# A change to a kernel

A Trainium2 kernel in raw Bass. Each change is traced through the code before it is run; then its result is given, and at the end why.

## The inputs

From the reference program:

~~~python
D_MODEL = 1024
BATCH = 1
SEQ = 512
DEPTH = 2
N_MEM = 256
EPS = 1e-6
MLA_HEADS = 8
MLA_Q_RANK = 384
MLA_KV_RANK = 256
MLA_NOPE = 64
MLA_ROPE = 32
MLA_V = 64
ROPE_BASE = 10000.0
Q_BLOCK = 128
HG_HEADS = 4
HG_KEY = 128
HG_VAL = 128
HG_CHUNK = 64
HG_KW = HG_HEADS * HG_KEY
HG_VW = HG_HEADS * HG_VAL
GM_GROUPS = 4
GM_GROUP_CH = 128
GM_CHUNK = 128
GM_WIDTH = GM_GROUPS * GM_GROUP_CH
X_HEADS = 4
X_HEAD_DIM = D_MODEL // X_HEADS
D_FF = -(-8 * D_MODEL // (3 * 256)) * 256
IN_SIZES = (MLA_Q_RANK, MLA_KV_RANK, MLA_ROPE,
            HG_KW, HG_KW, HG_VW, HG_VW,
            2 * GM_WIDTH,
            3 * D_MODEL)
IN_WIDTH = sum(IN_SIZES)
kernel_name = "hybrid_mla_hgrn2_gmlp_block"
_drawn_inputs = setup_inputs
def setup_inputs(seed: int = 0) -> dict:
    key = jax.random.key(seed)
    ks = iter(jax.random.split(key, 40))
    f32 = jnp.float32
    def w(shape, fan_in):
        return jax.random.normal(next(ks), shape, f32) * fan_in ** -0.5
    def gain(shape):
        return 1.0 + 0.05 * jax.random.normal(next(ks), shape, f32)
    L = DEPTH
    x = jax.random.normal(next(ks), (BATCH, SEQ, D_MODEL), f32)
    mem = jax.random.normal(next(ks), (BATCH, N_MEM, D_MODEL), f32)
    offset = jax.random.randint(next(ks), (BATCH, 1), 0, 1024, dtype=jnp.int32)
    positions = offset + jnp.arange(SEQ, dtype=jnp.int32)[None, :]
    return {
        "x": x, "mem": mem, "positions": positions,
        "mix_norm": gain((L, D_MODEL)),
        "w_in": w((L, D_MODEL, IN_WIDTH), D_MODEL),
        "mla_q_norm": gain((L, MLA_Q_RANK)),
        "mla_w_uq": w((L, MLA_Q_RANK, MLA_HEADS * (MLA_NOPE + MLA_ROPE)), MLA_Q_RANK),
        "mla_kv_norm": gain((L, MLA_KV_RANK)),
        "mla_w_ukv": w((L, MLA_KV_RANK, MLA_HEADS * (MLA_NOPE + MLA_V)), MLA_KV_RANK),
        "hg_lower_bounds": 0.5 * jax.random.normal(next(ks), (L, HG_KW), f32),
        "hg_head_norm": gain((L, HG_VAL)),
        "gm_ln_g": gain((L, GM_WIDTH)),
        "gm_ln_b": 0.02 * jax.random.normal(next(ks), (L, GM_WIDTH), f32),
        "gm_w_s": w((L, GM_GROUPS, GM_CHUNK, GM_CHUNK), GM_CHUNK),
        "gm_b_s": 1.0 + 0.02 * jax.random.normal(next(ks), (L, GM_GROUPS, GM_CHUNK), f32),
        "w_branch_a": w((L, MLA_HEADS * MLA_V, D_MODEL), MLA_HEADS * MLA_V),
        "w_branch_b": w((L, HG_VW, D_MODEL), HG_VW),
        "w_branch_c": w((L, GM_WIDTH, D_MODEL), GM_WIDTH),
        "w_mix_out": w((L, D_MODEL, D_MODEL), D_MODEL),
        "xa_norm": gain((L, D_MODEL)),
        "mem_norm": gain((L, D_MODEL)),
        "xa_w_q": w((L, D_MODEL, D_MODEL), D_MODEL),
        "xa_w_kv": w((L, D_MODEL, 2 * D_MODEL), D_MODEL),
        "xa_w_o": w((L, D_MODEL, D_MODEL), D_MODEL),
        "ffn_norm": gain((L, D_MODEL)),
        "ffn_w_in": w((L, D_MODEL, 2 * D_FF), D_MODEL),
        "ffn_w_out": w((L, D_FF, D_MODEL), D_FF),
        "final_norm": gain((D_MODEL,)),
    }
def setup_inputs(seed=0):
    import zlib
    import numpy as np
    out = dict(_drawn_inputs(seed))
    spreads = {}
    factors = {'mla_q_norm': 8.0,
     'mla_kv_norm': 6.441,
     'hg_lower_bounds': 12.187,
     'gm_ln_g': 3.35,
     'gm_ln_b': 8.0,
     'gm_b_s': 6.175,
     'xa_norm': 8.0,
     'mem_norm': 5.479}
    for name, (base, spread) in spreads.items():
        noise = np.random.default_rng([zlib.crc32(name.encode()), seed]).standard_normal(out[name].shape)
        drawn = base * np.exp(spread * noise) if base else spread * noise
        out[name] = __import__('jax').numpy.asarray(drawn.astype(out[name].dtype))
    for name, factor in factors.items():
        out[name] = (out[name] * factor).astype(out[name].dtype)
    return out
~~~

## The kernel

This version passes the check below. Parts that the changes do not touch are left out, as marked.

~~~python
from contextlib import ExitStack
import numpy as np
import concourse.bass as bass
from concourse import mybir
F32 = mybir.dt.float32
F32R = mybir.dt.float32r
BF16 = mybir.dt.bfloat16
I32 = mybir.dt.int32
ALU = mybir.AluOpType
ACT = mybir.ActivationFunctionType
AX = mybir.AxisListType
P = 128
DM, T, L, NM = 1024, 512, 2, 256
EPS = 1e-6
KT = DM // P
TT = T // P
QR, KVR, NOPE, ROPE, VD, HA = 384, 256, 64, 32, 64, 8
HG, CH = 4, 32
NCH = T // CH
XH, XD = 4, 256
FF = 2816
FT = FF // P
O_CQ, O_CKV = 0, QR
O_KR = O_CKV + KVR
O_HQ = O_KR + ROPE
O_HF, O_HI, O_HG = O_HQ + 512, O_HQ + 1024, O_HQ + 1536
O_GU = O_HQ + 2048
O_GV = O_GU + 512
O_GATE = O_GV + 512
NEG = -1e30
VECS = [("mix_norm", 8, L), ("final_norm", 8, 1), ("xa_norm", 8, L), ("mem_norm", 8, L), ("ffn_norm", 8, L), ("mla_q_norm", 3, L),
        ("mla_kv_norm", 2, L), ("hg_head_norm", 1, L), ("gm_ln_g", 4, L), ("gm_ln_b", 4, L),
        ("hg_lower_bounds", 4, L)]
VROW, VCUR, VN = {}, {}, {}
# ... lines 35 to 39 left out
VROWS, VCOLS = _r, _c
LEVELS = [16, 8, 4, 2, 1]
NL = len(LEVELS)
CUM, SUF = NL, NL + 1
C_ID, C_TRI, C_IDB, C_NEGB, C_SEG = 0, P, 2 * P, 5 * P // 2, 3 * P
C_MASK = C_SEG
C_FREQ = C_MASK + (NL + 1) * CH
CCOLS = C_FREQ + 2
TABLES = 4
# ... lines 49 to 65 left out
PART_OF = [(3,), (0, 1), (2,)]
PARTS = 3 * HA // 4
def part(s):
    return s // 3, PART_OF[s % 3]
def key_blocks(blocks):
    return [(kb, [i for i in blocks if i >= kb]) for kb in range(max(blocks) + 1)]
# ... lines 72 to 104 left out
PLAN = plan()
READERS_PLAN = list(PLAN)
# ... lines 107 to 109 left out
UNITS = [s[1:] for s in PLAN if s[0] == "u"]
UNIT_AT = {s: n for n, s in enumerate(UNITS)}
NU = len(UNITS)
FO_KT = [8, 8, 6]
GATES = [u for u in UNITS if u[0][:5] == "gate_"]
GATE_AT = {u: i for i, u in enumerate(GATES)}
Y_OF = [("y_" + u[0][-1], u[1]) for u in GATES]
NS, NR = 4, 3
LEFT_OUT = UNIT_AT[("y_b", 3)]
PLACE = [n + (n >= LEFT_OUT) for n in range(NU)]
assert (NU + 1) % NS == 0 and (NU + 1) % NR == 0
def user(place):
    return place - (place >= LEFT_OUT)
TOKEN_MAJOR = ("gv", "hi")
PRODUCTS = {"qn": 2, "qr": 2, "kn": 4, "v": TT}
TRANSFERS = {"qn": QR // P, "qr": QR // P, "kn": KVR // P, "v": KVR // P}
def last_of(name, j):
    return ("u", name, j * PRODUCTS[name] + PRODUCTS[name] - 1) if name in PRODUCTS else ("u", name, j)
# ... lines 128 to 143 left out
def build(nc, a, out, known):
# ... lines 145 to 148 left out
    with ExitStack() as ctx:
        sems = {}
        def sem(name):
            if name not in sems:
                sems[name] = ctx.enter_context(nc.semaphore(name))
            return sems[name]
        for e in ("tensor", "vector", "scalar", "gpsimd"):
            sem(e + "_done")
        def did(engine, *step):
            count[engine] = count.get(engine, 0) + 1
            counted["mark"][(at_layer[0], step)] = (engine, count[engine])
            return sem(engine + "_done"), 1
        def found(l, step):
            for k in ((l, step), (None, step)) if l is not None else ((None, step), (L - 1, step)):
                if k in mark:
                    return mark[k]
            return "tensor", 1
        def after(l, *step):
            engine, n = found(l, step)
            return sem(engine + "_done"), n
        def last_of_these(l, steps):
            return after(l, *max(steps, key=lambda x: found(l, x)[1]))
        def own(l, engine):
            return sem(engine + "_done"), count[engine]
        def earlier(l, engine):
            return sem(engine + "_done"), begun.get((l, engine), 1)
        def starts(engine):
            at_layer[0] = None
            count[engine] = 0
        def each_layer(engine):
            for l in range(L):
                at_layer[0] = l
                counted["begun"][(l, engine)] = count[engine]
                yield l
        def ends(engine):
            at_layer[0] = None
        TILE = 2048
        start = (nc.sbuf_base + 31) // 32 * 32
        def at(name, tile, shape, dt=F32):
            return nc.alloc_sbuf_tensor_at(name, shape, dt, offset=start + int(tile * TILE))
        xT = at("xT", 0, [P, KT, T])
# ... lines 190 to 192 left out
        wH = at("wH", 30, [P, NS, 1024], F32R)
        wL = at("wL", 38, [P, NS, 1024], F32R)
# ... lines 195 to 215 left out
        RA, RB, RC = B0 + 8, B0 + 16, B0 + 24
# ... lines 217 to 225 left out
        W = RC + 8
# ... lines 227 to 255 left out
        cqH = at("cqH", W + 6, [P, 3, T], F32R)
        cqL = at("cqL", W + 9, [P, 3, T], F32R)
        ckH = at("ckH", W + 12, [P, 2, T], F32R)
        ckL = at("ckL", W + 14, [P, 2, T], F32R)
        mv = at("mv", W, [P, TT, HA * VD])
        qr = at("qr", W + 4, [P, 2, T])
        qn = at("qn", W + 16, [P, 4, T])
        kn = at("kn", W + 20, [P, 4, T])
        qt = at("qt", W + 20, [P, 2, T])
        mp = at("mp", W + 6, [P, 2, 4, T])
        mpt = at("mpt", RC + 4, [P, 4, T])
        ssm = at("ssm", 48, [P, 2, 4, 8])
        ckv = at("ckv", W + 18, [P, 2, T])
        krt, krs = at("krt", 46, [P, T]), at("krs", 47, [P, T])
        kro = sqs
        fm = at("fm", RC + 4, [P, 2, T])
        oaH = at("oaH", RA, [P, 4, T], F32R)
        oaL = at("oaL", RA + 4, [P, 4, T], F32R)
        mgH = at("mgH", RB, [P, 8, T], F32R)
        mgL = at("mgL", W, [P, 8, T], F32R)
        mt = at("mt", W + 16, [P, 2, DM])
        mH = at("mH", W + 8, [P, KT, NM], F32R)
        mL = at("mL", W + 12, [P, KT, NM], F32R)
        xkH = at("xkH", W + 20, [P, KT, NM], F32R)
        xkL = at("xkL", W + 16, [P, KT, NM], F32R)
        mem_sq = at("mem_sq", W + 20, [P, DM])
        xvH = at("xvH", RB, [P, 2, DM], F32R)
        xvL = at("xvL", RB + 4, [P, 2, DM], F32R)
        xq = at("xq", W + 6, [P, 2, T])
        xqH = at("xqH", RA, [P, KT, T], F32R)
        xqL = at("xqL", RC, [P, KT, T], F32R)
        xoH = at("xoH", W, [P, KT, T], F32R)
        xoL = at("xoL", RA, [P, KT, T], F32R)
        xp = at("xp", B0, [P, 2, 4, NM])
        xptH = at("xptH", B0 + 4, [P, 2, 2, T], F32R)
        fH = at("fH", B0, [P, FT, T], F32R)
        fL = at("fL", W, [P, FT, T], F32R)
        pos = at("pos", W + 22, [P, T], I32)
        ang = at("ang", RB, [P, T])
        red, kk = at("red", RB + 1, [P, T]), at("turns", W + 21, [P, T])
        rows = at("rows", W, [P, P])
        lbw = at("lbw", W + 0.25, [P, 8, L * 4])
        xin = at("xin", RA, [P, TT, DM])
        otok = at("otok", W, [P, TT, DM])
        PS = ctx.enter_context(nc.psum_tensor("PS", [P, 8, 512], F32))
        X_BANK = [0, 1, 6, 0, 1, 7, 6, 0]
        def bank(*step):
            return PS[:, bank_of.get((at_layer[0], step), 0), :]
        def heads_of(t, s):
            quad, blocks = part(s)
            return t[:, 2 * quad:2 * quad + 2, blocks[0] * P:(blocks[-1] + 1) * P]
        def col(name, j=0):
            return cur[:, VCUR[name] + j:VCUR[name] + j + 1]
        block = ctx.enter_context(nc.Block())
        def low_done(l, n):
            return sem("weights_low"), l * NU + (n + 1 + NR)
        def high_done(l, n):
            return sem("weights_high"), l * NU + (n + 1)
        def next_splits(l, n):
            places = [PLACE[n] + NS] + ([PLACE[n] + 1 + NS] if PLACE[n] + 1 == LEFT_OUT else [])
            after_it = [(l, q) if q <= NU else (l + 1, q - NU - 1) for q in places if q != LEFT_OUT]
            return [(ll, user(q)) for ll, q in after_it if ll < L]
        X_BY = ["scalar", "vector"] * (KT // 2)
        def x_copied(kt):
            return sem("x_by_" + X_BY[kt]), kt // 2 + 1
        def source(l, name, j):
            def cols(w, lo, n, k0=0, kt=None):
                rows_ = w.shape[1] if kt is None else kt * P
                return w[bass.ds(l, 1), k0:k0 + rows_, lo:lo + n].rearrange("o (k p) n -> p (o k) n", p=P)
# ... lines 325 to 350 left out
        def quarter(n):
            c = slice(n * DM // 4, (n + 1) * DM // 4)
            return xin[:, :, c], a["x"][0].rearrange("(i p) d -> p i d", p=P)[:, :, c]
        def stored(i, c0, c1):
            return out[0, i * P:(i + 1) * P, c0:c1], otok[:, i, c0:c1]
        def mixer_tables(queue, l):
            queue.dma_start(gws[:], a["gm_w_s"][l:l + 1].rearrange("o g t s -> t (o g) s")).then_inc(sem("gws_in"), 16)
            queue.dma_start(gbs[:].rearrange("p g t -> p (g t)"),
                            a["gm_b_s"].rearrange("l g t -> l (g t)")[l:l + 1, :].broadcast_to([P, T])).then_inc(sem("gbs_in"), 16)
            queue.dma_start(mask[:].rearrange("p n t -> p (n t)"), a["consts"][:, C_MASK:C_MASK + (NL + 1) * CH]).then_inc(sem("mask_in"), 16)
        def transfers(n):
            return TRANSFERS.get(UNITS[n][0], 1)
        def weights_of(n, t, slots, b=0):
            kt, m = shape_of(*UNITS[n])
            t = t[:, PLACE[n] % slots, :]
            if UNITS[n][0] in ("qn", "kn"):
                t = t[:, 0:kt * m]
                return t.rearrange("p (f e b c) -> p b f e c" if slots == NR else "p (f b e c) -> p b f e c", e=2, b=2, c=NOPE)[:, b]
            if UNITS[n][0] != "kr":
                return t[:, 0:kt * m]
            if slots == NR:
                return t[:, 0:KT * ROPE].rearrange("p (k o c) -> p k o c", o=1, c=ROPE).broadcast_to([P, KT, 2, ROPE])
            return t[:, 0:kt * m].rearrange("p (k a g c) -> p k a g c", a=2, g=2, c=ROPE)[:, :, b]
# ... lines 374 to 424 left out
        def raw_in(l, n):
            s = PLACE[n] % NR
            same = [q for q in range(NU) if PLACE[q] % NR == s]
            return sem(f"raw_in{s}"), l * 16 * sum(map(transfers, same)) + 16 * sum(transfers(q) for q in same if q <= n)
        @block.gpsimd
        def _(pool):
            starts("gpsimd")
            nc.gpsimd.memset(ones[:], 1.0).then_inc(*did("gpsimd", "ones_set"))
            ends("gpsimd")
        @block.tensor
        def _(pe):
# ... lines 436 to 440 left out
            def reader_done(l, step):
                return x_copied(step[1]) if step[0] == "x_copied" else after(l, *step)
            def take(l, step, reader, keep=False, held=None):
                b = 7 if keep else turn[0] % 7
                turn[0] += not keep
                if readers[b] and held is not None:
                    held.append(readers[b])
                elif readers[b]:
                    pe.wait_ge(*reader_done(*readers[b]))
                readers[b] = (l, reader)
                counted["bank"][(at_layer[0], step)] = b
                return PS[:, b, :]
            def last_of_each(l, held):
                for e in ("scalar", "vector"):
                    steps = [x for x in held if found(*x)[0] == e]
                    if steps:
                        ll, step = max(steps, key=lambda x: found(*x)[1])
                        pe.wait_ge(*after(ll, *step))
            def busy(n):
                for _ in range(n):
                    nc.tensor.matmul(PS[:, 7, 0:P], ones[:], ones[:], start=True, stop=True)
            def sum_of_squares(l, o, *step):
                pe.wait_ge(*after(l, "sum_lo", *step))
                nc.tensor.matmul(o, onesR[:], sumH[:], start=True, stop=False)
                nc.tensor.matmul(o, onesR[:], sumL[:], start=False, stop=True).then_inc(*did("tensor", *step))
            pe.wait_ge(*after(None, "ones_set"))
            busy(9)
            pe.wait_ge(sem("ident_in"), 16)
            def x_transposed(kt, b):
                if kt % 2 == 0:
                    pe.wait_ge(sem(f"x_in{kt // 2}"), 16)
                for i in range(TT):
                    last = nc.tensor.transpose(PS[:, b, i * P:(i + 1) * P], xin[:, i, kt * P:(kt + 1) * P], ident[:])
                last.then_inc(sem("x_turned"), 1)
# ... lines 475 to 479 left out
            BEGUN = {"xo": KT // 2, "y_a": 2}
            def unit(l, name, j, begin=False):
# ... lines 482 to 487 left out
                else:
                    pe.wait_ge(*low_done(l, n))
                def product(o, xh, xl, first=True, last=True, key=None, k0=0, ks=None):
                    for k in ks or range(kts):
                        if key:
                            pe.wait_ge(*after(l, *key(k)))
                        w0, w1 = wH[:, s, k * m:(k + 1) * m], wL[:, s, k * m:(k + 1) * m]
                        nc.tensor.matmul(o, w0, xh(k0 + k), start=(first and k == 0), stop=False)
                        nc.tensor.matmul(o, w0, xl(k0 + k), start=False, stop=False)
                        ins = nc.tensor.matmul(o, w1, xh(k0 + k), start=False, stop=(last and k == kts - 1))
                    return ins
                def in_two(xh, xl, key):
                    if begin:
                        return product(take(l, me, ("ev", name, j)), xh, xl, key=key, ks=range(BEGUN[name]))
                    return product(PS[:, counted["bank"][(l, me)], :], xh, xl, key=key, ks=range(BEGUN[name], kts))
# ... lines 503 to 519 left out
                elif name in TOKEN_MAJOR:
                    if j == 0:
                        tm_banks[:] = [take(l, (name, i), (name + "_ev", i)) for i in range(TT)]
                    if first:
# ... lines 524 to 532 left out
                        for i in range(TT):
                            for k in range(kts):
                                ins = nc.tensor.matmul(tm_banks[i], hH[:, k, i * P:(i + 1) * P], wL[:, s, k * m:(k + 1) * m], start=False, stop=False)
                        ins.then_inc(*did("tensor", *me))
                        for kt in range(4, KT):
                            if kt >= 6:
# ... lines 539 to 541 left out
                    if name == "gv":
                        pe.wait_ge(sem("mix_h_ready"), l * KT + kts * (j + 1))
                    passes = [((hH, wH), (hL, wH), (hH, wL))]
                    for q, some in enumerate(passes):
                        if q:
                            pe.wait_ge(*low_done(l, n))
                        for i in range(TT):
# ... lines 549 to 552 left out
                            if j == 3 and i < TT - 1:
                                ins.then_inc(*did("tensor", name + "_t", i))
                    ins.then_inc(*(did("tensor", *me)))
                    return
                elif name in ("y_a", "y_b", "y_c"):
# ... lines 558 to 571 left out
                            nc.tensor.matmul(o, w0, xl[:, k, :], start=False, stop=False)
                            ins = nc.tensor.matmul(o, w1, xh[:, k, :], start=False, stop=(k == kts - 1))
                        ins.then_inc(*did("tensor", *out_))
                    return
                elif name == "v":
                    for i in range(TT):
                        o = take(l, ("u", name, i), ("ev", name, i))
                        for k in range(kts):
                            xh, xl = ckH[:, k, i * P:(i + 1) * P], ckL[:, k, i * P:(i + 1) * P]
                            w0, w1 = wH[:, s, k * m:(k + 1) * m], wL[:, s, k * m:(k + 1) * m]
                            nc.tensor.matmul(o, xh, w0, start=(k == 0), stop=False)
                            nc.tensor.matmul(o, xh, w1, start=False, stop=False)
                            ins = nc.tensor.matmul(o, xl, w0, start=False, stop=(k == kts - 1))
                        if i < TT - 1:
                            ins.then_inc(*did("tensor", "u", name, i))
                    ins.then_inc(*did("tensor", "u", name, TT - 1))
                    return
                elif name == "mix":
                    key = (lambda k: ("mg_lo", k)) if j == 0 else None
                    ins = product(take(l, me, ("ev", name, j)), tile(mgH), tile(mgL), key=key)
                elif name == "xk":
                    key = (lambda k: ("m_lo", k)) if j == 0 else None
                    ins = product(take(l, me, ("ev", name, j))[:, 0:NM], tile(mH), tile(mL), key=key)
                elif name == "xv":
                    if j % 4 == 0:
                        xv_banks[:] = [take(l, ("xv", j // 4, i), ("ev", "xv", j // 4, i)) for i in range(2)]
                    for i in range(2):
                        for k in range(kts):
                            kk_ = (j % 4) * 2 + k
                            xh, xl = mH[:, kk_, i * P:(i + 1) * P], mL[:, kk_, i * P:(i + 1) * P]
                            w0, w1 = wH[:, s, k * m:(k + 1) * m], wL[:, s, k * m:(k + 1) * m]
                            nc.tensor.matmul(xv_banks[i], xh, w0, start=(kk_ == 0), stop=False)
                            nc.tensor.matmul(xv_banks[i], xh, w1, start=False, stop=False)
                            ins = nc.tensor.matmul(xv_banks[i], xl, w0, start=False, stop=(kk_ == KT - 1))
                elif name == "xo":
                    key = (lambda k: ("xo_lo", k)) if j == 0 else None
                    ins = in_two(tile(xoH), tile(xoL), key) if j < 2 else product(take(l, me, ("ev", name, j)), tile(xoH), tile(xoL), key=key)
                else:
                    m_, third = j // 3, j % 3
                    if third == 0:
                        fo_bank[:] = [take(l, ("fo", m_), ("ev", "fo", m_))]
                    key = (lambda k: ("f_lo", k + sum(FO_KT[:third]))) if m_ == 0 else None
                    ins = product(fo_bank[0], tile(fH), tile(fL), first=(third == 0), last=(third == 2),
                                  key=key, k0=sum(FO_KT[:third]))
                if not begin:
                    ins.then_inc(*did("tensor", *me))
            xv_banks, fo_bank, tm_banks = [None, None], [None], [None] * TT
            for l in each_layer("tensor"):
                for step in PLAN:
# ... lines 621 to 647 left out
                    elif kind == "gm_sum":
                        o = take(l, ("gm_sum",), ("gb", 3))
                        pe.wait_ge(*after(l, "gwT", 3))
                        nc.tensor.matmul(o, ones[:], gwT[:].rearrange("p g t -> p (g t)"), start=True, stop=True).then_inc(*did("tensor", "gm_sum"))
                    elif kind == "gm_mix":
                        for g in range(4):
# ... lines 654 to 862 left out
        def _(act):
            starts("scalar")
            act.dma_start(ident[:], a["consts"][:, C_ID:C_ID + P]).then_inc(sem("ident_in"), 16)
            def high(l, which, j, gain_):
                nc.scalar.activation(hH[:, j, :], xT[:, j, :], ACT.Copy, scale=gain_).then_inc(*did("scalar", "h_hi", which, j))
            def square_of(l, which, j):
                nc.scalar.activation(sqs[:] if j == 0 else sq[:, j % 2, :], xT[:, j, :], ACT.Square)\
                    .then_inc(*did("scalar", "sq", which, j))
            def x_in(kt):
                act.wait_ge(sem("x_turned"), kt + 1)
                nc.scalar.activation(xT[:, kt, :], PS[:, X_BANK[kt], :], ACT.Copy).then_inc(sem("x_by_scalar"), 1)
            def high_in(kt):
                act.wait_ge(*x_copied(kt))
                if kt == 0:
                    act.wait_ge(*after(None, "vecs"))
                high(None, "start", kt, vecs[:, VROW["mix_norm"] + kt:VROW["mix_norm"] + kt + 1])
            def split(l, n):
                act.wait_ge(*raw_in(l, n))
                if PLACE[n] >= NS:
                    nm, j = UNITS[user(PLACE[n] - NS)]
                    act.wait_ge(*after(l, *last_of(nm, j)))
                elif l:
                    act.wait_ge(*after(l - 1, "u", *UNITS[user(PLACE[n] - NS + NU + 1)]))
                if UNITS[n][0] in ("qn", "kn"):
                    nc.scalar.activation(weights_of(n, wH, NS, 1), weights_of(n, raw, NR, 1), ACT.Copy)
                nc.scalar.activation(weights_of(n, wH, NS), weights_of(n, raw, NR), ACT.Copy).then_inc(sem("weights_high"), 1)
            def residual(l, j, which, last_unit):
                act.wait_ge(*after(l, "ev", last_unit, j))
                if which != "mix" or j < 2:
                    high(l, which, j, col({"mix": "mix_norm", "xa": "xa_norm", "ffn": "ffn_norm"}[which], j))
                if j >= 3:
                    act.wait_ge(*after(l, "sqs", which, j - 2))
                square_of(l, which, j)
            def sum_high(l, total, *step):
                act.wait_ge(*after(l, *total))
                nc.scalar.activation(sumH[:], sqs[:], ACT.Copy).then_inc(*did("scalar", "sum_hi", *step))
            def root(l, which):
                sum_high(l, ("sqs", which), "nrm", which)
                act.wait_ge(*after(l, "nrm", which))
                nc.scalar.activation(rh[:], bank("nrm", which), ACT.Sqrt, scale=1.0 / DM, bias=EPS).then_inc(*did("scalar", "std", which))
# ... lines 903 to 907 left out
            for l in each_layer("scalar"):
# ... lines 909 to 932 left out
                for step in READERS_PLAN:
                    kind = step[0]
                    if kind == "u":
# ... lines 936 to 944 left out
                        elif name in TOKEN_MAJOR:
                            if j == 3:
                                for i in range(TT):
                                    act.wait_ge(*after(l, *((name + "_t", i) if i < TT - 1 else me)))
                                    if name == "gv":
                                        if i == 0:
# ... lines 951 to 953 left out
                                    else:
                                        nc.scalar.activation(hvt[i][:], bank("hi", i), ACT.Copy, scale=rmt[:, i:i + 1]).then_inc(*did("scalar", "hi_ev", i))
                        elif name in ("hq", "hg"):
                            act.wait_ge(*after(l, "sc", name, j))
# ... lines 958 to 963 left out
                        elif name in ("cq", "ckv"):
# ... lines 965 to 969 left out
                                s_ = ytmp[:] if j == 0 else csq[:]
                                if j == 0:
                                    act.wait_ge(*after(l, "norm_q_sum"))
                                    act.wait_ge(*after(l, "ev", "y_c", 7))
                            nc.scalar.activation(s_, src, ACT.Square).then_inc(*did("scalar", "ev", name, j))
                            if (name, j) == ("cq", 2):
                                sum_high(l, ("norm_q_sum",), "norm_q")
                            if name == "ckv":
                                nc.scalar.activation(ckH[:, j, :], src, ACT.Copy, scale=col("mla_kv_norm", j)).then_inc(*did("scalar", "ckv_hi", j))
                        elif name == "kr":
                            act.wait_ge(*after(l, "sc", name, j))
                            for to, of in ((0, P // 2), (P // 2, 0)):
                                act.dma_start(krs[to:to + P // 2, :], krt[of:of + P // 2, :]).then_inc(sem("kr_swapped"), 16)
                        elif name == "v":
                            for i in range(TT):
                                act.wait_ge(*after(l, "u", name, i))
                                if i == 0:
                                    act.wait_ge(*after(l, "rkt_r"))
                                nc.scalar.activation(mv[:, i, :], bank("u", name, i), ACT.Copy, scale=rkt[:, i:i + 1]).then_inc(*did("scalar", "ev", name, i))
                        elif name == "xk":
                            act.wait_ge(*after(l, *me))
                            nc.scalar.activation(xkH[:, j, :], bank(*me)[:, 0:NM], ACT.Copy).then_inc(*did("scalar", "xk_hi", j))
                        elif name == "xv":
                            if j % 4 == 3:
                                act.wait_ge(*after(l, *me))
                                if j == 3:
                                    act.wait_ge(*after(l, "u", "mix", 7))
                                for i in range(2):
                                    nc.scalar.activation(xvH[:, i, (j // 4) * 512:(j // 4 + 1) * 512], bank("xv", j // 4, i), ACT.Copy)\
                                        .then_inc(*did("scalar", "xv_hi", j // 4, i))
                            for ll, q in next_splits(l, n):
                                split(ll, q)
                        elif name == "xq":
                            act.wait_ge(*after(l, "sc", "xq", j))
                            nc.scalar.activation(xqH[:, j, :], xq[:, j % 2, :], ACT.Copy).then_inc(*did("scalar", "xq_hi", j))
                        elif name == "fg":
                            act.wait_ge(*after(l, "sc", name, j))
                            nc.scalar.activation(gate[:, j % 2, :], gate[:, j % 2, :], ACT.Silu).then_inc(*did("scalar", "ev", name, j))
                        elif name == "mix":
                            residual(l, j, "xa", "mix")
                        elif name == "xo":
                            residual(l, j, "ffn", "xo")
                        elif name == "fo" and j % 3 == 2 and j // 3 < KT - 1:
# ... lines 1013 to 1016 left out
                    elif kind == "spread":
                        act.wait_ge(*after(l, "spread"))
                        nc.scalar.activation(rh[:], bank("spread"), ACT.Copy).then_inc(*did("scalar", "rh", "mix"))
                    elif kind == "norm":
                        root(l, step[1])
# ... lines 1022 to 1060 left out
                    elif kind == "gm_mix":
                        for g in range(4):
                            act.wait_ge(*after(l, "gc", g))
                            nc.scalar.activation(gcH[:, g, :], gu[:, g, :], ACT.Copy).then_inc(*did("scalar", "gc_hi", g))
                    elif kind == "hg_b":
                        h = step[1]
# ... lines 1067 to 1071 left out
                    elif kind == "hg_suft":
                        h = step[1]
                        act.wait_ge(*after(l, "hg_suft", h))
                        if h:
                            act.wait_ge(*after(l, "hg_state", h - 1))
                        nc.scalar.activation(suft[:].rearrange("p i c -> p (i c)"), bank("hg_suft", h), ACT.Copy).then_inc(*did("scalar", "suft", h))
                    elif kind == "hg_out":
                        h = step[1]
# ... lines 1080 to 1089 left out
                    elif kind == "hg_ob":
                        h = step[1]
                        act.wait_ge(*after(l, "o_t", h))
                        nc.scalar.activation(obH[:, h, :], onrm[:], ACT.Copy).then_inc(*did("scalar", "ob_hi", h))
                    elif kind == "cq_split":
                        act.wait_ge(*after(l, "hg_out", HG - 1))
                        for k in range(QR // P):
                            nc.scalar.activation(cqH[:, k, :], cq[k][:], ACT.Copy, scale=col("mla_q_norm", k)).then_inc(*did("scalar", "cq_hi", k))
                    elif kind == "norm_q":
                        act.wait_ge(*after(l, kind))
# ... lines 1100 to 1104 left out
                    elif kind == "rkv":
                        act.wait_ge(*after(l, "rkv_b"))
                        act.wait_ge(*after(l, "norm_q_sum"))
                        nc.scalar.activation(rkv[:], bank("rkv"), ACT.Copy).then_inc(*did("scalar", "rkv"))
                    elif kind == "mla_s":
                        s = step[1]
# ... lines 1111 to 1121 left out
                    elif kind == "mla_t":
# ... lines 1123 to 1127 left out
                        for q in (0, 1):
                            nc.scalar.activation(mpt[:, q, 0:n], bank("mla_t", s, q)[:, 0:n], ACT.Copy).then_inc(*did("scalar", "pt", s, q))
                    elif kind == "mla_v":
                        s = step[1]
                        act.wait_ge(*after(l, "mla_v", s))
                        dst, src = heads_of(oaH, s), bank("mla_v", s)
                        nc.scalar.activation(dst, src[:, 0:2 * dst.shape[-1]].rearrange("p (c t) -> p c t", c=2), ACT.Copy).then_inc(*did("scalar", "oa_hi", s))
                        if s == PARTS - 1:
                            act.dma_start(mt[:], a["mem"][0].rearrange("(i p) d -> p i d", p=P)).then_inc(sem("mem_in"), 16)
# ... lines 1137 to 1157 left out
                    elif kind == "x_t":
# ... lines 1159 to 1161 left out
                        for kb in range(2):
                            act.wait_ge(*after(l, "x_t", h, kb))
                            nc.scalar.activation(xptH[:, h % 2, kb, :], bank("x_t", h, kb), ACT.Copy).then_inc(*did("scalar", "xpt_hi", h, kb))
                    elif kind == "x_v":
                        h = step[1]
# ... lines 1167 to 1180 left out
                act.wait_ge(*after(None, "ev", "fo", kt) if kt >= 2 else (sem("mix_h_ready"), L * KT + kt + 1))
# ... lines 1182 to 1196 left out
        def _(dve):
            starts("vector")
            V = nc.vector
# ... lines 1200 to 1206 left out
            def low_x(l, which, j, hi, gain_):
                dve.wait_ge(*after(l, "h_hi", hi, j))
                V.scalar_tensor_tensor(out=hL[:, j, :], in0=xT[:, j, :], scalar=gain_, in1=hH[:, j, :].bitcast(F32),
                                       op0=ALU.mult, op1=ALU.subtract)\
                    .then_inc(*((sem("mix_h_ready"), 1) if which == "mix" else did("vector", "h_lo", which, j)))
            def add_square(l, which, j, sq_of, last=False):
                if j < 1:
                    return
                dve.wait_ge(*after(l, "sq", sq_of, j))
                dve.wait_ge(*own(l, "vector"))
                V.tensor_tensor(sqs[:], sqs[:], sq[:, j % 2, :], ALU.add).then_inc(
                    *(did("vector", "sqs", which) if last else did("vector", "sqs", which, j)))
            def x_in(kt):
                dve.wait_ge(sem("x_turned"), kt + 1)
                V.tensor_copy(xT[:, kt, :], PS[:, X_BANK[kt], :]).then_inc(sem("x_by_vector"), 1)
            def low_in(kt):
                low_x(None, "mix", kt, "start", vecs[:, VROW["mix_norm"] + kt:VROW["mix_norm"] + kt + 1])
# ... lines 1224 to 1226 left out
            def residual(l, name, j, which, step):
                dve.wait_ge(*after(l, *step))
                V.tensor_tensor(xT[:, j, :], xT[:, j, :], bank(*step) if name != "fo" else bank("fo", j), ALU.add)\
                    .then_inc(*did("vector", "ev", name, j))
                g = {"mix": "mix_norm", "xa": "xa_norm", "ffn": "ffn_norm"}[which]
                for k in ([j - 1] if j and name != "fo" else []) + ([KT - 1] if j == KT - 1 and which != "mix" else []):
                    low_x(l, which, k, which, col(g, k))
                    add_square(l, which, k, which, last=(k == KT - 1))
            def normed(l, me, dst, src, scale):
                V.tensor_tensor(dst, src, scale, ALU.mult).then_inc(*did("vector", *me))
            def low(l, dst, src, hi, waits, *step):
                dve.wait_ge(*after(l, *waits))
                V.tensor_tensor(dst, src, hi.bitcast(F32), ALU.subtract).then_inc(*did("vector", *step))
            def sum_low(l, *step):
                low(l, sumL[:], sqs[:], sumH[:], ("sum_hi",) + step, "sum_lo", *step)
# ... lines 1242 to 1261 left out
            def weight_low(l, n):
                dve.wait_ge(*high_done(l, n))
                if UNITS[n][0] in ("qn", "kn"):
                    V.tensor_tensor(weights_of(n, wL, NS, 1), weights_of(n, raw, NR, 1), weights_of(n, wH, NS, 1).bitcast(F32), ALU.subtract)
                low_at = weights_of(n, wH, NS, 1) if UNITS[n][0] == "kr" else weights_of(n, wL, NS)
                V.tensor_tensor(low_at, weights_of(n, raw, NR), weights_of(n, wH, NS).bitcast(F32), ALU.subtract)\
                    .then_inc(sem("weights_low"), 1)
            for l in each_layer("vector"):
# ... lines 1270 to 1283 left out
                for step in READERS_PLAN:
# ... lines 1285 to 1293 left out
                    elif kind == "lb" and l == 0:
                        R = VROW["hg_lower_bounds"]
# ... lines 1296 to 1448 left out
                    elif kind == "hg_attn":
# ... lines 1450 to 1459 left out
                        dve.wait_ge(*own(l, "vector"))
                        V.tensor_reduce(attn[:, half], mprod[:].rearrange("p i n t -> p i t n"), AX.X, ALU.add).then_inc(*did("vector", "attn", h, half))
                    elif kind == "hg_state":
                        h = step[1]
                        dve.wait_ge(*after(l, "hg_state", h))
                        for c in range(NCH - 1):
# ... lines 1466 to 1469 left out
                            else:
                                dve.wait_ge(*own(l, "vector"))
                                V.scalar_tensor_tensor(out=st[:, c + 1, :], in0=st[:, c, :], scalar=eb[:, c // 8, c % 8:c % 8 + 1], in1=u,
                                                       op0=ALU.mult, op1=ALU.add).then_inc(*did("vector", *nm))
                    elif kind == "hg_rs":
                        h = step[1]
# ... lines 1476 to 1501 left out
                    elif kind in ("kr_rot", "q_rot"):
# ... lines 1503 to 1506 left out
                        if kind == "kr_rot":
                            dve.wait_ge(sem("kr_swapped"), l * 32 + 32)
                            V.tensor_tensor(krt[:], krt[:], krs[:], ALU.add).then_inc(*did("vector", "kr_sum"))
                        dve.wait_ge(*own(l, "vector"))
                        V.tensor_tensor(dst, src, cosT[:], ALU.mult).then_inc(*did("vector", "rc", *done))
# ... lines 1512 to 1514 left out
                        dve.wait_ge(*own(l, "vector"))
                        V.tensor_tensor(dst, dst, spare[:], ALU.add).then_inc(*did("vector", *done))
                    elif kind == "mem_1":
                        dve.wait_ge(*after(l, "m_std"))
# ... lines 1519 to 1522 left out
                    elif kind == "mem":
                        for k in range(KT):
                            if k % 2 == 0:
                                dve.wait_ge(*after(l, "m_hi", k + 1))
                            V.scalar_tensor_tensor(out=mL[:, k, :], in0=bank("m_t", k // 2)[:, (k % 2) * NM:(k % 2 + 1) * NM],
                                                   scalar=col("mem_norm", k), in1=mH[:, k, :].bitcast(F32),
                                                   op0=ALU.mult, op1=ALU.subtract).then_inc(*did("vector", "m_lo", k))
                    elif kind == "mla_s":
                        s = step[1]
# ... lines 1532 to 1591 left out
                    elif kind == "u":
# ... lines 1593 to 1598 left out
                        elif name == "hf":
                            dve.wait_ge(*after(l, *step))
                            if j == 0:
                                dve.wait_ge(*after(l, "rh", "mix"))
                            dve.wait_ge(*own(l, "vector"))
                            normed(l, ("sc", name, j), t2[:], b, rh[:])
                        elif name in ("hq", "hg"):
                            dve.wait_ge(*after(l, *step))
                            dve.wait_ge(*own(l, "vector"))
                            normed(l, ("sc", name, j), (hq if name == "hq" else hsg)[:, j % 2, :], b, rh[:])
                        elif name[:5] == "gate_":
                            i = GATE_AT[(name, j)]
                            dve.wait_ge(*after(l, *step))
                            dve.wait_ge(*own(l, "vector"))
                            normed(l, ("sc", name, j), gate[:, i % 2, :], b, rh[:])
                        elif name == "xq":
                            dve.wait_ge(*after(l, *step))
                            dve.wait_ge(*own(l, "vector"))
                            normed(l, ("sc", name, j), xq[:, j % 2, :], b, rh[:])
                            low(l, xqL[:, j, :], xq[:, j % 2, :], xqH[:, j, :], ("xq_hi", j), "xq_lo", j)
                        elif name == "xk":
                            low(l, xkL[:, j, :], b[:, 0:NM], xkH[:, j, :], ("xk_hi", j), "ev", "xk", j)
                        elif name == "xv":
                            if j % 4 == 3:
                                for i in range(2):
                                    c = slice((j // 4) * 512, (j // 4 + 1) * 512)
                                    low(l, xvL[:, i, c], bank("xv", j // 4, i), xvH[:, i, c], ("xv_hi", j // 4, i), "ev", "xv", j // 4, i)
                        elif name == "fg":
                            dve.wait_ge(*after(l, *step))
                            dve.wait_ge(*own(l, "vector"))
                            normed(l, ("sc", name, j), gate[:, j % 2, :], b, rh[:])
                        elif name == "kr":
                            dve.wait_ge(*after(l, *step))
                            dve.wait_ge(*own(l, "vector"))
                            normed(l, ("sc", name, j), krt[:], b, rh[:])
                        elif name in ("qn", "qr", "kn"):
                            if name == "kn":
                                dve.wait_ge(*after(l, "rkv"))
                            dve.wait_ge(*own(l, "vector"))
                            for g in range(j * PRODUCTS[name], (j + 1) * PRODUCTS[name]):
                                dve.wait_ge(*after(l, "u", name, g))
                                dst = {"qn": qn, "qr": qt, "kn": kn}[name][:, g, :]
                                normed(l, ("ev", name, g), dst, bank("u", name, g), (rkv if name == "kn" else rstd)[:])
                        elif name[:2] == "y_":
# ... lines 1643 to 1646 left out
                            dst = acc[:, j, :] if name == "y_c" else ytmp[:]
                            V.scalar_tensor_tensor(out=dst, in0=gate[:, i % 2, :], scalar=1.0, in1=b, op0=ALU.add, op1=ALU.mult).then_inc(*did("vector", "ev", name, j))
                            if name != "y_c":
                                dve.wait_ge(*own(l, "vector"))
                                V.tensor_tensor(acc[:, j, :], acc[:, j, :], ytmp[:], ALU.add).then_inc(*did("vector", "acc", name, j))
                            if name == "y_a":
                                for k in ([j - 1] if j else []) + ([7] if j == 7 else []):
# ... lines 1654 to 1656 left out
                        elif name in ("cq", "ckv"):
# ... lines 1658 to 1661 left out
                            if j:
                                s_, t, m_ = (sqs[:], sq[:, j % 2, :], 2) if name == "cq" else (ytmp[:], csq[:], 1)
                                dve.wait_ge(*after(l, "ev", name, j))
                                dve.wait_ge(*own(l, "vector"))
                                V.tensor_tensor(s_, s_, t, ALU.add).then_inc(
                                    *(did("vector", "norm_" + name[1:] + "_sum") if j == m_ else did("vector", "nq", j)))
                                if (name, j) == ("cq", 2):
# ... lines 1669 to 1704 left out
def kernel(**inputs):
# ... lines 1706 to 1711 left out
    for _ in range(3):
        nc = bacc.Bacc("TRN2", target_bir_lowering=False, num_devices=1, dynamic_dma_scratch_size=1024)
        a = {name: nc.dram_tensor("in_" + name, v.shape, mybir.dt.from_np(v.dtype), kind="ExternalInput").ap()
             for name, v in arrays.items()}
        out = nc.dram_tensor("out", (1, T, DM), F32, kind="ExternalOutput").ap()
# ... lines 1717 to 1720 left out
~~~

## The check

Each version is built for the chip and then run in the instruction-level simulator with its race detector on. The run must end, and the outputs must be finite and agree with the reference within bounds. A version can fail by a data race, a semaphore race, a deadlock, NaN or inf, wrong values, a read of memory that it has not written, or a refusal by the build. The simulator fills memory that was never written with NaN and refuses most reads of bytes that still belong to an earlier tile.

## Change 1, to the kernel above

~~~diff
--- before.py
+++ after.py
@@ -276,6 +276,8 @@
         mt = at("mt", W + 16, [P, 2, DM])
         mH = at("mH", W + 8, [P, KT, NM], F32R)
         mL = at("mL", W + 12, [P, KT, NM], F32R)
+        mHL = at("mHL", W + 8, [P, 2, KT, NM], F32R)
+        xks = at("xks", 46, [P, 2, NM])
         xkH = at("xkH", W + 20, [P, KT, NM], F32R)
         xkL = at("xkL", W + 16, [P, KT, NM], F32R)
         mem_sq = at("mem_sq", W + 20, [P, DM])
@@ -590,8 +592,12 @@
                     key = (lambda k: ("mg_lo", k)) if j == 0 else None
                     ins = product(take(l, me, ("ev", name, j)), tile(mgH), tile(mgL), key=key)
                 elif name == "xk":
-                    key = (lambda k: ("m_lo", k)) if j == 0 else None
-                    ins = product(take(l, me, ("ev", name, j))[:, 0:NM], tile(mH), tile(mL), key=key)
+                    o = take(l, me, ("ev", name, j))
+                    for k in range(kts):
+                        if j == 0:
+                            pe.wait_ge(*after(l, "m_lo", k))
+                        nc.tensor.matmul(o.rearrange("p (a n) -> p a n", a=2), wH[:, s, k * m:(k + 1) * m], mHL[:, :, k, :], start=(k == 0), stop=(k == kts - 1), skip_group_check=True)
+                        ins = nc.tensor.matmul(o[:, 0:NM], wL[:, s, k * m:(k + 1) * m], mH[:, k, :], start=False, stop=(k == kts - 1), skip_group_check=True)
                 elif name == "xv":
                     if j % 4 == 0:
                         xv_banks[:] = [take(l, ("xv", j // 4, i), ("ev", "xv", j // 4, i)) for i in range(2)]
@@ -988,7 +994,9 @@
                                 nc.scalar.activation(mv[:, i, :], bank("u", name, i), ACT.Copy, scale=rkt[:, i:i + 1]).then_inc(*did("scalar", "ev", name, i))
                         elif name == "xk":
                             act.wait_ge(*after(l, *me))
-                            nc.scalar.activation(xkH[:, j, :], bank(*me)[:, 0:NM], ACT.Copy).then_inc(*did("scalar", "xk_hi", j))
+                            nc.scalar.activation(xks[:, j % 2, :], bank(*me)[:, NM:2 * NM], ACT.Copy).then_inc(*did("scalar", "xk_rest", j))
+                            act.wait_ge(*after(l, "xk_sum", j))
+                            nc.scalar.activation(xkH[:, j, :], xks[:, j % 2, :], ACT.Copy).then_inc(*did("scalar", "xk_hi", j))
                         elif name == "xv":
                             if j % 4 == 3:
                                 act.wait_ge(*after(l, *me))
@@ -1617,7 +1625,9 @@
                             normed(l, ("sc", name, j), xq[:, j % 2, :], b, rh[:])
                             low(l, xqL[:, j, :], xq[:, j % 2, :], xqH[:, j, :], ("xq_hi", j), "xq_lo", j)
                         elif name == "xk":
-                            low(l, xkL[:, j, :], b[:, 0:NM], xkH[:, j, :], ("xk_hi", j), "ev", "xk", j)
+                            dve.wait_ge(*after(l, "xk_rest", j))
+                            V.tensor_tensor(xks[:, j % 2, :], xks[:, j % 2, :], b[:, 0:NM], ALU.add).then_inc(*did("vector", "xk_sum", j))
+                            low(l, xkL[:, j, :], xks[:, j % 2, :], xkH[:, j, :], ("xk_hi", j), "ev", "xk", j)
                         elif name == "xv":
                             if j % 4 == 3:
                                 for i in range(2):
~~~

### Trace

1. The hunks in order.
 - Hunk 1 adds two fixed-address tensors. `mHL` is at `W + 8`, [P, 2, KT, NM], F32R. `xks` is at tile 46, [P, 2, NM], fp32.
 - Hunk 2 (tensor, `xk`) replaces `product` with two matmuls per k. One writes all 512 columns of the taken bank from `mHL[:, :, k, :]`; the other writes columns 0:256 from `mH` with `wL`.
 - Hunk 3 (scalar, `xk`) copies bank columns 256:512 to `xks[:, j % 2]` ("xk_rest"), waits for "xk_sum", and makes `xkH` from `xks`.
 - Hunk 4 (vector, `xk`) waits for "xk_rest", adds columns 0:256 in place ("xk_sum"), and makes `xkL` from `xks`.

2. Does `mHL` name the same bytes as `mH` and `mL`? `mH` is 8 x 256 x 4 = 8192 bytes, four tiles, W+8 to W+12. `mL` begins at W+12. `mHL` has a stride of 8192 bytes over its second dimension, so `mHL[:, 0, k, :]` is `mH[:, k, :]` and `mHL[:, 1, k, :]` is `mL[:, k, :]`. Its end is W+16, where `mt` begins. Nothing new is occupied. The step between the two parts lies inside a partition's row, which is how the Trainium skill's SBUF page says later dimensions are walked.

3. Are those bytes written before the first read? At j = 0 the tensor engine waits for `("m_lo", k)` before each k. The vector's "mem" step writes `mL[:, k, :]` with that mark, after `dve.wait_ge(*after(l, "m_hi", k + 1))` at even k. For k = 0 this covers m_hi 1, and so k = 0 and 1. For k = 6 it covers m_hi 7, and so 6 and 7. Both halves are complete at each read. For j = 1 to 7 the earlier waits on the tensor queue cover everything.

4. Matmul shapes: the stationary is `wH[:, s, k * m:(k + 1) * m]`. `xkH[:, j, :]` takes the whole 128-partition result, so m = 128. Moving is [P, 2, 256] = 512 elements, and the output view is [P, 2, 256] of fp32, exactly 2048 bytes or one bank. That is within the one-bank output limit and the 512 moving limit. Both operands are F32R.

5. Accumulation: could the half-width matmul disturb the wide group? At k = 0, `start=True` clears the bits of the bank and overwrites all 512 columns, setting their bits. Then `wL * mH` with `start=False` adds in columns 0:256. At k = 4 both matmuls add. At k = 7 the wide one has `stop=True` and the narrow one still adds afterwards. The Trainium skill's PSUM page says `last_mm` has no effect on the bits, so the add is sound. No second `start=True` enters the bank. The result is wH·mH + wL·mH in the left half and wH·mL in the right half. Those are the same three products `product` formed; only the final addition moves to the vector engine. `skip_group_check=True` is passed on both; whether the builder takes the keyword is not visible in the printed lines.

6. Which event frees the bank? `take` registers `("ev", "xk", j)` as reader. That mark is on the vector's `low`, later than "xk_sum", which itself waits for "xk_rest". Both reads of the bank are therefore finished when the next taker passes. The scalar read of columns 256:512 and the vector read of 0:256 share a bank. Do they coincide? `dve.wait_ge(*after(l, "xk_rest", j))` stands before the vector read and the scalar's next access is to SBUF, so they cannot.

7. Next the handshake over `xks`, with j = 0: scalar writes slot 0; vector adds into slot 0 after xk_rest 0; scalar reads it after xk_sum 0; vector's `low` waits for `xk_hi` 0, which followed xk_sum 0. So the vector's own write to read is ordered through semaphores and does not rely on the queue. The in-place add reads each element at the address it writes.

8. Slot reuse: j = 2 writes slot 0. Is `low` of j = 0 finished? Scalar passed xk_sum 1 before reaching xk_rest 2. The vector counter includes the increment of `("ev", "xk", 0)` before that of xk_sum 1, so the value requires it. The skill gives VectorE as strict FIFO. The same holds at j = 7 against 5. Scalar's read in xk_hi 0 is before low 0, hence also closed. The layer change has far more waits between.

9. Does tile 46 hold something live? Printed `krt` is exactly there, 2048 bytes, the size of `xks` (2 x 256 x 4). `krs` at 47 and the end of `wL` at 38 + 8 = 46 are untouched. `krt` is written by the `kr` unit, read by the two swap DMAs, and read and added to in place by kr_rot. The DMAs are waited for through "kr_swapped" by the vector. The mem work follows the last mla_v, where `mt` is loaded, and attention needs the rotated key first. Scalar's xk_rest 0 waits for tensor xk 0, which waits for vector m_lo marks, later on the vector queue than kr_rot. In layer 1, the `krt` write is on the vector queue after its last `xks` access and behind `dve.wait_ge(*own(l, "vector"))`, and scalar's last read (xk_hi 7) was waited for by `low` 7. Another tensor declared at 46 in lines 195 to 215 cannot be excluded: those lines are left out.

10. Deadlock: scalar now waits for vector inside an `xk` step. Vector waits for xk_rest, which needs only the tensor engine, so the pair itself has no cycle. Weight splitting could close one: vector's `weight_low` waits for `high_done`, which scalar's `split` raises. If scalar split after its wait while vector took the low part first, both would stand still. The printed `xv` branch has its own split loop and `xk` has none, so the `xk` splits lie in left-out lines 936 to 944, which precede the branch. They would thus be issued before the xk_sum wait. `xq`, with scalar waiting for `("sc", "xq", j)`, has the same dependency shape. The vector position of `weight_low` is not printed, but with scalar splitting first either position is free of a cycle.

11. Are the new marks resolvable? `did` records "xk_rest" on scalar and "xk_sum" on vector per layer. The build repeats three times with known marks, and counts do not depend on the values waited for. Bank assignment is unchanged, with one `take` per `xk` as before.

12. Values: `xks` holds the fp32 sum; `xkH` is its F32R rounding and `xkL` the remainder, as before from PSUM. The biased source of error would be a lost term, and step 5 found none.

13. Weighing: no fault follows from the printed lines. The riskiest new access is scalar's write of `xks[:, 0, :]` over `krt`. It is closed by the tensor's `pe.wait_ge(*after(l, "m_lo", k))` behind kr_rot on the vector queue. Residual doubt lies with a hidden tenant of tile 46 and the hidden place of the weight splits. The forecast is a pass.

Verdict before the run: it passes the check (chance of passing: 80 in 100).

### Result

The version read memory that it had not written, or went out of bounds.

~~~text
RuntimeError: Attempt to read data for sbuf tensor mHL_145 (id: 102) accessed memory that's potentially conflicting with
  - mH_143 (line 188, 
~~~

## Trying a fix

The message, cut after `mH_143 (line 188,`, says that a read through tensor `mHL_145` meets memory conflicting with `mH_143`. Three separate `at` calls declare `mH`, `mL` and `mHL`. The vector's "mem" step writes `mL[:, k, :]`; the scalar writes of `mH` are left out, but likely use that name. The tensor engine then waits for `("m_lo", k)` and reads `mHL[:, :, k, :]`. Address and order are right, yet nothing was ever written through `mHL`, so the bytes belong to other tensors. The added read through `mHL` set this off. A repair must give writers and readers one owner. Making `mH` and `mL` views of `mHL` covers every use, the `xv` reads and left-out ones included. `xks` is written and read under its own name.

~~~diff
--- before.py
+++ after.py
@@ -275,7 +275,6 @@
         mgL = at("mgL", W, [P, 8, T], F32R)
         mt = at("mt", W + 16, [P, 2, DM])
-        mH = at("mH", W + 8, [P, KT, NM], F32R)
-        mL = at("mL", W + 12, [P, KT, NM], F32R)
         mHL = at("mHL", W + 8, [P, 2, KT, NM], F32R)
+        mH, mL = mHL[:, 0, :, :], mHL[:, 1, :, :]
         xks = at("xks", 46, [P, 2, NM])
         xkH = at("xkH", W + 20, [P, KT, NM], F32R)
~~~

All accesses now name one tensor at the same addresses, so the wide read meets bytes that its own tensor's writes supplied. No byte, count or wait changes. The views keep the shape [P, KT, NM], and slicing a slice already occurs in `weights_of`. Risks are a left-out use that needs a tensor rather than a view, and a later fault hidden by this stop, such as the unseen place of the weight splits. A pass is expected. Chance of passing: 84 in 100.

The patched version passed the check.

The run confirms that one owner for both halves satisfies the check; the patched version was not run on a chip. Addresses, instructions and waits are the same, so the patch only quiets the check, and it gives up nothing of the change. Writing both halves through `mHL` alone would leave the reads through `mH` and `mL`, in the narrow matmul, in `xv` and in the vector's "mem" step, with the same fault, so every access would have to be renamed; the scalar writes lie in left-out lines, and the cause's word on their name is an inference, marked likely.

## Why change 1 failed

The deciding rule is the check's: it "refuses most reads of bytes that still belong to an earlier tile". Ownership goes by allocated tensor, not by address. The added declaration alone is not the fault: the passing kernel already declares tensors over one another, such as `qn` and `mt` at `W + 16`. The read through `mHL` is what was refused. Before the change, `product` read each half under the name it was written by.

On a chip, the matmul would read the bytes just written, ordered by the `("m_lo", k)` waits. Only the checker objects; a chip run is not shown. The repair satisfies the ownership rule by naming and moves no data.

The trace in hindsight. Step 13's "no fault follows from the printed lines" is false, and so is its forecast. Step 3 stopped short. It asked "Are those bytes written before the first read?" and its answer holds for addresses and waits, but it never asked under which name the bytes were written. Step 2 took the aliasing as harmless with "Nothing new is occupied."

The printed code was enough: `V.scalar_tensor_tensor(out=mL[:, k, :], ...)` is printed, the diff adds no write to `mHL`, and The check states the refusal.

Step 13 ranked `xks` over `krt` as the riskiest new access, although each of those is written under its own name before it is read. Step 5's doubt about `skip_group_check=True` and step 10's about the splits did not come about: the patched version keeps both pieces of code unchanged.

To carry over. When a change adds a second fixed-address tensor over live bytes and reads through it, check that the bytes were written through that same tensor; for most reads equal addresses and correct waits do not satisfy this simulator, while views sliced from one tensor do.
